# A change to a kernel

A Trainium2 kernel in Tile. Each change is traced through the code before it is run; then its result is given, and at the end why.

## The inputs

From the reference program:

~~~python
D_MODEL = 1024
BATCH = 1
SEQ = 512
DEPTH = 1
D_MIX = D_MODEL
CONV_W = D_MIX // 4
LRU_W = (D_MIX - CONV_W) // 2
GLA_V = D_MIX - CONV_W - LRU_W
CONV_K = 31
LRU_CONV_K = 4
LRU_BLOCKS = 6
LRU_BW = LRU_W // LRU_BLOCKS
LRU_C = 8.0
GLA_HEADS = 4
GLA_DV = GLA_V // GLA_HEADS
GLA_DK = GLA_DV // 2
GLA_RANK = 16
GLA_TAU = 16.0
GLA_CHUNK = 64
IN_WIDTH = 2 * CONV_W + 2 * LRU_W + 2 * GLA_HEADS * GLA_DK + GLA_V + GLA_RANK + GLA_V
N_GROUPS = 4
EXPERTS_PER_GROUP = 4
TOP_K = 2
D_EXPERT = D_MODEL // 2
EPS = 1e-6
DEPTH_2 = 2
GRID_W = 64
NA_HEADS = 8
NA_HEAD_DIM = 64
NA_WIN_ROWS = 8
NA_WIN_COLS = 16
NA_QCOL_BLOCK = NA_WIN_COLS
NA_KCOL_BLOCK = 2 * NA_WIN_COLS
SW_HEADS = 8
SW_KV_HEADS = 2
SW_HEAD_DIM = 64
SW_WINDOW = 128
SW_BLOCK = 128
REL_BUCKETS = 32
REL_MAX_DIST = 128
D_FF = 2816
N_BRANCHES = 2
NEG = -1e30
NA_WIDTH = NA_HEADS * NA_HEAD_DIM
SW_Q_WIDTH = SW_HEADS * SW_HEAD_DIM
SW_KV_WIDTH = SW_KV_HEADS * SW_HEAD_DIM
_drawn_inputs = setup_inputs
def setup_inputs(seed=0):
    out = dict(first_inputs(seed))
    for name, value in second_inputs(seed + 1).items():
        if name != "x":
            out[name + "_2"] = value
    return out
def setup_inputs(seed=0):
    import zlib
    import numpy as np
    out = dict(_drawn_inputs(seed))
    spreads = {}
    factors = {'g_mix': 6.214,
     'conv_dw_b': 7.455,
     'conv_ln_g': 8.0,
     'conv_ln_b': 8.0,
     'lru_conv_b': 6.082,
     'lru_b_a': 8.0,
     'lru_b_i': 8.0,
     'gla_b_gate': 8.0,
     'gla_norm_g': 8.0,
     'g_ffn': 5.124,
     'b_route_group': 8.0,
     'b_route_expert': 8.0,
     'mix_norm_2': 4.49,
     'b_gate_2': 8.0,
     'na_q_norm_2': 8.0,
     'na_k_norm_2': 8.0,
     'na_rpb_2': 5.418,
     'sw_q_norm_2': 8.0,
     'sw_k_norm_2': 8.0,
     'sw_sink_2': 8.0,
     't5_rel_table_2': 8.0}
    for name, (base, spread) in spreads.items():
        noise = np.random.default_rng([zlib.crc32(name.encode()), seed]).standard_normal(out[name].shape)
        drawn = base * np.exp(spread * noise) if base else spread * noise
        out[name] = __import__('jax').numpy.asarray(drawn.astype(out[name].dtype))
    for name, factor in factors.items():
        out[name] = (out[name] * factor).astype(out[name].dtype)
    return out
~~~

## The kernel

This version passes the check below. Parts that the changes do not touch are left out, as marked.

~~~python
import itertools
import math
from contextlib import ExitStack
import numpy as np
import concourse.bacc as bacc
import concourse.bass as bass
import concourse.tile as tile
from concourse import mybir
from concourse.bass_utils import run_bass_kernel_spmd
F32 = mybir.dt.float32
F32R = mybir.dt.float32r
I32 = mybir.dt.int32
AF = mybir.ActivationFunctionType
OP = mybir.AluOpType
AX = mybir.AxisListType
PSUM = bass.MemoryType.PSUM
DRAM = bass.MemoryType.DRAM
EPS = 1e-6
NEG = -1e30
P = 128
S = 512
D = 1024
KT = D // P
MT, MR, MB = 19, 3, 8
ORDER = "c0 q1 v l0 q0 r1 c1 r2 r2 r1 g r0 w l2 l1 r0 k w o"
NL = 2
FF = 22
FH = 11
def _ap(a, off, dims):
    return bass.AP(tensor=a.tensor, offset=a.offset + off, ap=[list(d) for d in dims])
class K:
    def __init__(self, ctx, tc, A):
        self.tc, self.nc, self.A = tc, tc.nc, A
        pool = lambda name, bufs, **kw: ctx.enter_context(tc.tile_pool(name=name, bufs=bufs, **kw))
        self.cpool = pool("const", 1)
        self.xpool = pool("x", 1)
        self.wpool = pool("w", 1)
        self.spool = pool("small", 4)
        self.pspool = pool("ps", 1, space=PSUM)
        self.dpool = pool("dram", 1, space=DRAM)
        self.n = 0
        nc = self.nc
        self.ident = self.const([P, P], "ident")
        nc.gpsimd.memset(self.ident, 0.0)
        nc.gpsimd.affine_select(self.ident, self.ident, pattern=[[1, P]], compare_op=OP.not_equal,
                                fill=1.0, base=0, channel_multiplier=-1)
        self.ones_d = self.const([P, 1], "ones_d")
        nc.vector.memset(self.ones_d, 1.0 / D)
        self.ones = self.const([P, P], "ones")
        nc.gpsimd.memset(self.ones, 1.0)
        self.head_ones = self.const([P, 2], "head_ones")
        nc.vector.memset(self.head_ones, 0.0)
        for i in range(2):
            nc.vector.memset(self.head_ones[64 * i:64 * i + 64, i:i + 1], 1.0 / 64)
    def nm(self, s):
        self.n += 1
# ... lines 57 to 59 left out
    def phase(self, ctx, name, tiles, raws=0):
        self.tpool = ctx.enter_context(self.tc.tile_pool(name=name, bufs=1, reuse_waits="tile"))
        self.tbufs, self.raws, self.nraw = tiles, raws, 0
        return self.tpool
    def t(self, dt=F32, name="t"):
        return self.tpool.tile([P, 512], dt, name=self.nm(name), tag="t", bufs=self.tbufs)
    def after(self, *ins):
        ctx = ExitStack()
        for i in ins:
            ctx.enter_context(self.tc.issue_after(i.ins))
        return ctx
    def xt(self, dt=F32):
        return self.xpool.tile([P, 512], dt, name=self.nm("x"), tag="x", bufs=13)
# ... lines 73 to 75 left out
    live = {}
    def free(self, tag, n=1):
        self.live[tag] -= n
    def ps(self, tag, held=False):
        if held:
            self.live[tag] = self.live.get(tag, 0) + 1
        return self.pspool.tile([P, 512], F32, name=self.nm(tag), tag=tag, bufs=self.PS[tag])
    def weights(self, src, width=2048):
        return self.convert(self.raw(src, width), width)
    def convert(self, raw, width=2048, parts=2):
        nc = self.nc
        hi = self.wpool.tile([P, 2048], F32R, name=self.nm("hi"), tag="hi", bufs=3)
        lo = self.wpool.tile([P, 2048], F32R, name=self.nm("lo"), tag="lo", bufs=3)
        for n in range(parts):
            c = slice(n * width // parts, (n + 1) * width // parts)
            nc.scalar.copy(hi[:, c], raw[:, c])
            nc.vector.tensor_tensor(lo[:, c], raw[:, c], hi[:, c].bitcast(F32), op=OP.subtract)
        return hi, lo
    def raw(self, src, width=2048):
        n = self.nraw % (3 + self.raws)
        self.nraw += 1
        pool, bufs = (self.wpool, 3) if n < 3 else (self.tpool, self.raws)
        raw = pool.tile([P, 2048], F32, name=self.nm("raw"), tag="raw", bufs=bufs)
        self.nc.sync.dma_start(raw[:, :width], src)
        return raw
    def mm3(self, out, lhs, rhs, first, last):
        mm = self.nc.tensor.matmul
        mm(out, lhsT=lhs[0], rhs=rhs[0], start=first, stop=False)
        mm(out, lhsT=lhs[0], rhs=rhs[1], start=False, stop=False)
        mm(out, lhsT=lhs[1], rhs=rhs[0], start=False, stop=last)
# ... lines 106 to 133 left out
class Interleave:
# ... lines 135 to 151 left out
    def run(self):
        k = self.k
        ok = lambda c: c[1] is None or k.live.get(c[1][0], 0) + c[1][1] <= k.PS[c[1][0]]
        while self.chains or self.fills:
# ... lines 156 to 159 left out
            elif self.fills:
                try:
                    cost = next(self.fills[0])
                except StopIteration:
                    self.fills.pop(0)
# ... lines 165 to 175 left out
def block2(k, x, l, out=None, first=None):
    nc, A = k.nc, k.A
# ... lines 178 to 184 left out
        hi, lo = [], []
# ... lines 186 to 194 left out
    def spread(y):
        ps = k.ps("pt")
# ... lines 197 to 200 left out
        nc.scalar.copy(r, ps)
        return r
    def first_scale(squares):
# ... lines 204 to 212 left out
        ps = k.ps("pt")
        for j, a in enumerate((squares[-1], gained)):
# ... lines 215 to 224 left out
        ps = k.ps("pt")
# ... lines 226 to 230 left out
    def ffn(pre, final, first=None):
# ... lines 232 to 243 left out
        else:
            hi, lo, ssum = norm_operands(k.g2[pre][:, l])
# ... lines 246 to 248 left out
        def evacuate(pg, pu, hid):
# ... lines 250 to 255 left out
            nc.scalar.copy(h, u)
            nc.vector.tensor_tensor(o, u, h.bitcast(F32), op=OP.subtract)
            hid.append((h, o))
        for half in range(2):
            hid = []
            for f in range(half * FH, (half + 1) * FH):
                whi, wlo = ready.pop(0) if ready else k.weights(gu[l, f])
                pg, pu = (k.ps("o"), k.ps("o")) if f == 2 else (k.ps("mm"), k.ps("s"))
                for i in range(KT):
# ... lines 265 to 277 left out
                    if (f, i) == (2, 0):
                        r = next(rs)
                        while todo:
                            evacuate(*todo.pop(0), hid)
# ... lines 282 to 287 left out
                if first and f == 2:
                    r1 = next(rs)
                if first and 2 < f < 3 + KT:
                    d = f - 3
                    y = k.xt()
                    nc.vector.scalar_tensor_tensor(y, x[d], first.v["g_final"][:, d:d + 1], r1, op0=OP.mult, op1=OP.mult)
                    x[d] = y
            for d in range(KT):
                whi, wlo = k.weights(dn[l, half, d], FH * P)
                ps = k.ps("mm")
# ... lines 298 to 300 left out
                y = k.xt()
# ... lines 302 to 332 left out
    def softmax_tail(p, lo, hi, nmx, sm, col):
        nc.scalar.activation(p[:, lo:hi], p[:, lo:hi], AF.Exp, bias=nmx[:, col:col + 1],
                             accum_out=sm[:, col:col + 1])
    def na_bias(h):
        raw = k.tpool.tile([P, 272], F32, name=k.nm("braw"), tag="braw", bufs=2)
        nc.gpsimd.dma_start(raw, k.na_src[l * 8 + h].rearrange("j r c n -> (j r c) n"))
        b = k.tpool.tile([P, 3, 4, 8, 8], F32, name=k.nm("bna"), tag="bna", bufs=2)
        for ty, off, order in ((0, 16, ((0, 4, 0),)), (1, 8, ((0, 1, 3), (1, 4, 0))), (2, 0, ((0, 4, 0),))):
            src = raw[:, off:off + 256].rearrange("p (r s c) -> p s r c", r=8, s=4)
# ... lines 342 to 346 left out
    def transposed(grp, evac):
        pt = k.ps("pt", True)
        for a, src in enumerate(grp):
# ... lines 350 to 352 left out
        (nc.scalar.copy if evac else nc.vector.tensor_copy)(pT[:, :w], pt[:, :w])
        k.free("pt")
        return pT
    def na_head(h, q, kk, vt, b, po, done):
# ... lines 357 to 359 left out
        for pair in range(2):
# ... lines 361 to 363 left out
            for c2 in range(2):
# ... lines 365 to 370 left out
                else:
                    g1, g2 = (4, 1) if cb == 1 else (6, 3)
                    nc.tensor.matmul(ps[:, o:o + 64], lhsT=lhs, rhs=kk[half, 64 * g1:64 * g1 + 64],
                                     start=True, stop=True)
                    nc.tensor.matmul(ps[:, o + 64:o + 256], lhsT=lhs, rhs=kk[half, 64 * g2:64 * g2 + 192],
# ... lines 376 to 410 left out
    def split(ps, view=None):
        h, o = k.t(F32R, "oh"), k.t(F32R, "ol")
        if view is None:
            nc.scalar.copy(h, ps)
            nc.vector.tensor_tensor(o, ps, h.bitcast(F32), op=OP.subtract)
        else:
            src = nat(ps)
            nc.scalar.copy(per(h), src)
            nc.vector.tensor_tensor(per(o), src, per(h.bitcast(F32)), op=OP.subtract)
        return h, o
    def sw_head(hq, q, kk, vt, po, done):
# ... lines 422 to 444 left out
        nc.scalar.activation(sk, mx, AF.Exp, bias=sink)
# ... lines 446 to 453 left out
        for c0 in range(0, len(chunks), 4):
            grp = chunks[c0:c0 + 4]
            yield "pt", 1
            pT = transposed([pp[n][:, P * j:P * j + P] for n, _, j, _ in grp], c0 != 4)
            yield 0.5, 0.9
            for a, (n, kb, j, nj) in enumerate(grp):
# ... lines 460 to 463 left out
    def mix():
        hi, lo, ssum = norm_operands(k.g2["mix"][:, l])
# ... lines 466 to 472 left out
            ps = k.ps("mm", True)
# ... lines 474 to 491 left out
        def na_ready(i):
            if ("q", i) in st and ("k", i) in st:
                bias = [na_bias(h) for h in (2 * i, 2 * i + 1)]
                il.chain(heads(i, None, None, None, ona, na_head,
                               [(h, st["q", i], st["k", i], vt, b) for h, b in zip((2 * i, 2 * i + 1), bias)], None))
# ... lines 497 to 510 left out
        def values(vn):
# ... lines 512 to 517 left out
            nc.scalar.copy(vs, pt)
# ... lines 519 to 522 left out
        def fill():
# ... lines 524 to 526 left out
                ps = k.ps("mm", True)
# ... lines 528 to 555 left out
            for n in range(2, 17):
# ... lines 557 to 559 left out
                for j in range(2):
# ... lines 561 to 576 left out
                    else:
# ... lines 578 to 580 left out
                        nc.scalar.activation(g, g, AF.Tanh, scale=0.5, bias=k.hbgate[:, l * 16 + i:l * 16 + i + 1])
# ... lines 582 to 594 left out
            ps = k.ps("mm", True)
# ... lines 596 to 602 left out
        for d in range(KT):
# ... lines 604 to 611 left out
            nc.scalar.copy(h, m)
            nc.vector.tensor_tensor(o, m, h.bitcast(F32), op=OP.subtract)
            mg.append((h, o))
        for d in range(KT):
            if d % 2 == 0:
                blk = k.weights(A["wout2"][l, d // 2])
            ps = k.ps("mm")
# ... lines 619 to 621 left out
            y = k.xt()
# ... lines 623 to 625 left out
    mix()
    ffn("ffn2", out is not None)
def block2_consts(k, first):
    nc, A = k.nc, k.A
    k.g2 = {}
    for n in ("ffn1", "mix", "ffn2"):
        k.g2[n] = k.const([P, 2, KT], "g2" + n)
        nc.sync.dma_start(k.g2[n], A["g2_" + n])
    gf = first.v["g_final"]
    k.final_g2 = k.const([P, KT], "final_g2")
    nc.vector.tensor_tensor(k.final_g2, gf, k.g2["ffn1"][:, 0], op=OP.mult)
# ... lines 637 to 645 left out
    nc.sync.dma_start(k.sink, _ap(A["sink"], 0, [[0, P], [1, 16]]))
# ... lines 647 to 654 left out
    nc.sync.dma_start(oh[:32], A["t5_onehot"])
    msk = k.t(name="t5mask")
    nc.sync.dma_start(msk[:8], _ap(A["sw_mask"], 0, [[0, 8], [1, 512]]))
    ps = k.ps("pt")
    nc.tensor.matmul(ps[:8], lhsT=tab, rhs=oh[:32], start=True, stop=True)
    vec = k.t(name="t5vec")
    nc.vector.tensor_tensor(vec[:8], ps[:8], msk[:8], op=OP.add)
    line = k.dpool.tile([8, 512], F32, name="sw_vec", tag="sw_vec")
    nc.sync.dma_start(line, vec[:8])
    k.sw_src = k.dpool.tile([8, P, 384], F32, name="sw_src", tag="sw_src")
    nc.sync.dma_start(k.sw_src, _ap(line, 127, [[512, 8], [-1, P], [1, 384]]))
def na_windows(k):
    k.na_src = k.dpool.tile([16, 2, 8, 8, 272], F32, name="na_src", tag="na_src")
    for j in range(2):
        for c in range(8):
            k.nc.gpsimd.dma_start(k.na_src[:, j, :, c, :],
                                  _ap(k.A["na_rpb"], 255 - 8 * j - c, [[544, 16], [-32, 8], [1, 272]]))
class Block1:
    def __init__(self, k, ctx):
        self.k, self.nc, self.A = k, k.nc, k.A
        nc = self.nc
        self.vec = k.const([P, VEC_W], "vec")
        nc.scalar.dma_start(self.vec, self.A["vec"])
        self.v = {n: self.vec[:, a:a + w] for n, (a, w) in VEC.items()}
    def row(self, off, n):
        t = self.k.t(name="row")
        self.nc.gpsimd.dma_start(t[:, :n], _ap(self.A["rows"], off, [[0, P], [1, n]]))
        return t
    def mix(self):
        k, nc, A, v = self.k, self.nc, self.A, self.v
        with ExitStack() as ctx:
            self._mix(k.phase(ctx, "mix", 41))
            with self.k.tc.manual_schedule(engines={mybir.EngineType.PE}):
                self.out_project()
                self.route()
    def _mix(self, pool):
        k, nc, A, v = self.k, self.nc, self.A, self.v
        il = Interleave(k)
        self.x = x = [[None, None] for _ in range(4)]
        for h in range(2):
            for t in range(4):
                x[t][h] = k.xt()
                nc.sync.dma_start(x[t][h], A["x"][P * t:P * t + P, 512 * h:512 * h + 512])
        self.moe_consts()
        wa, wi, wm = k.t(name="wa"), k.t(name="wi"), k.t(name="wm")
        nc.scalar.dma_start(wa[:, :384], A["mats"][:, 0:384])
        nc.scalar.dma_start(wi[:, :384], A["mats"][:, 384:768])
        nc.scalar.dma_start(wm[:, :416], A["mats"][:, 768:1184])
        self.wroute = wm[:, 256:416].rearrange("p (k n) -> p k n", n=20)
        cact = k.const([P, KT], "cact")
        nc.scalar.activation(cact, v["c"], AF.Silu)
        ss = k.small([P, 8], "ss", bufs=2)
        for t in range(4):
            for h in range(2):
                j = k.t(name="sq")
                nc.scalar.activation(j, x[t][h], AF.Square, accum_out=ss[:, 2 * t + h:2 * t + h + 1])
        s4 = k.small([P, 4], "s4")
        nc.vector.tensor_tensor(s4, ss[:, 0:8:2], ss[:, 1:8:2], op=OP.add)
        r = k.inv_sqrt(s4, 4, "rs", scale=1.0 / D)
        xT = []
        xn = []
        for t in range(4):
            xn.append([])
# ... lines 718 to 721 left out
        for i in range(KT):
# ... lines 723 to 726 left out
            nc.scalar.copy(o, pt)
            xT.append(o)
        acc = [k.t(name="acc") for _ in range(4)]
        for i in range(KT):
            if i < 3:
                raw = k.raw(A["ada0"][i])
            else:
                raw = k.wpool.tile([P, 2048], F32R, name=k.nm("ada"), tag=("hi", "lo")[i % 2], bufs=3).bitcast(F32)
                nc.sync.dma_start(raw, A["ada0"][i])
            for q in range(4):
                src = raw[:, 512 * q:512 * q + 512]
# ... lines 738 to 743 left out
        for j in (*range(8, 16), *range(8)):
            nc.tensor.matmul(pm[:, j:j + 1], lhsT=acc[j // 4][:, P * (j % 4):P * (j % 4) + P], rhs=k.ones[:, 0:1],
# ... lines 746 to 748 left out
        nc.scalar.copy(mod[:, 0:8], pm[:, 0:8])
        hi, lo = [], []
        for i in range(KT):
            g, b = mod[:, 8 + i:9 + i], mod[:, i:i + 1]
            h, o = k.t(F32R, "xh"), k.t(F32R, "xl")
            last_a = nc.scalar.activation(h, xT[i], AF.Identity, scale=g, bias=b)
# ... lines 755 to 773 left out
        def taps(x, w, n, bias):
            u = k.t(name="u")
            nc.vector.tensor_scalar(u, x, w[:, n - 1:n], bias, op0=OP.mult, op1=OP.add)
# ... lines 777 to 789 left out
        def conv_norm():
# ... lines 791 to 817 left out
            for i in range(2):
                nc.vector.tensor_tensor(us[i], us[i], ps, op=OP.mult)
                th, z = k.t(name="th"), k.t(name="z")
                nc.scalar.activation(th, us[i], AF.Tanh, scale=lnh[:, i:i + 1], bias=lnh[:, 2 + i:3 + i])
# ... lines 822 to 845 left out
        def lru_x(i, ps):
            x3 = k.t(name="x3")
            nc.scalar.copy(x3, ps)
# ... lines 849 to 851 left out
        def lru_y(i, ps):
            y, w, th = k.t(name="y"), k.t(name="w"), k.t(name="th")
            nc.scalar.activation(w, ps, AF.Square)
            nc.scalar.copy(y, ps)
# ... lines 856 to 861 left out
        def lru(i, xc):
# ... lines 863 to 868 left out
            ra, gi, th, a = (k.t(name="lr") for _ in range(4))
            nc.scalar.activation(ra, pa, AF.Sigmoid, bias=v["lru_b"][:, i:i + 1])
            nc.scalar.activation(gi, pi, AF.Sigmoid, bias=v["lru_b"][:, 3 + i:4 + i])
# ... lines 872 to 901 left out
        nc.gpsimd.dma_start(norm_g[:, :384], _ap(A["rows"], ROW_NORM_G, [[0, P], [1, 384]]))
        def gla_in(key, ps):
            t = k.t(name="qk")
            nc.scalar.copy(t, ps)
# ... lines 906 to 916 left out
        def gla():
# ... lines 918 to 930 left out
            for p in range(2):
                y, n = kd[p]
                nc.scalar.activation(n, n, AF.Ln, bias=1.0)
# ... lines 934 to 953 left out
            for h in range(4):
                p, hh = divmod(h, 2)
                rows = slice(64 * hh, 64 * hh + 64)
                yield "s", 1
                ps = k.ps("s", True)
                for t in range(4):
                    c = slice(P * t, P * t + P)
                    nc.tensor.matmul(ps[:, c], lhsT=ki[p][rows, c], rhs=qi[p][rows, c], start=True, stop=True)
# ... lines 962 to 972 left out
            for p in range(2):
# ... lines 974 to 978 left out
                (nc.scalar.copy if p else nc.vector.tensor_copy)(o, pt)
# ... lines 980 to 985 left out
            for p in range(2):
                yield "s", 2
                kv = [k.ps("s", True) for _ in range(2)]
                for t in range(4):
                    for par in range(2):
                        pr = slice(64 * par, 64 * par + 64)
                        for hh in range(2):
                            rows = slice(64 * hh, 64 * hh + 64)
                            h = 2 * p + hh
                            nc.tensor.matmul(kv[par][rows, 96 * t:96 * t + 96],
# ... lines 996 to 998 left out
                for c in range(7):
                    for hh in range(2):
                        rows = slice(64 * hh, 64 * hh + 64)
                        e = slice(96 * hh, 96 * hh + 96)
                        src = kv[c % 2][rows, 96 * (c // 2):96 * (c // 2) + 96]
                        if c == 0:
                            nc.vector.tensor_copy(st[rows, 0, e], src)
                        else:
                            nc.vector.scalar_tensor_tensor(st[rows, c, e], st[rows, c - 1, e], dec[p][rows, c:c + 1],
# ... lines 1008 to 1013 left out
            for t in range(4):
# ... lines 1015 to 1027 left out
                nc.scalar.copy(o[:, :384], po[:, :384])
# ... lines 1029 to 1054 left out
            ps = k.ps("mm", True)
# ... lines 1056 to 1061 left out
            ps = k.ps("mm", True)
# ... lines 1063 to 1077 left out
        def qk_in(i):
            with k.after(last_a, last_v):
                blk = k.weights(W[2 + i])
            for j, n in enumerate("qk"):
                gla_in((n, i), fm(blk, j))
                yield 5.2
        def v_in():
            blks = [k.weights(WT[i], 1536) for i in range(2)]
            for t in range(4):
                ps = tm(blks, t)
                o = k.t(name="vt")
                nc.scalar.copy(o[:, :384], ps[:, :384])
                k.free("mm")
                vt.append(o)
                yield 3.9
        def lru_in(b):
            blk = k.weights(W[4 + b])
            for j in range(2):
                n = 2 * b + j
                (lru_y if n > 2 else lru_x)(n % 3, fm(blk, j))
                yield 5.2
        def gates():
            blks = [k.weights(WT[i], 1536) for i in range(2, 4)]
            for t in range(4):
                out_gate(t, tm(blks, t))
                yield 3.9
        with k.after(last_p):
            na_windows(k)
        def consts():
            block2_consts(k, self)
            yield 0
        self.rows, self.cact = {}, cact
        parts = {"c0": conv(0), "c1": conv(1), "q0": qk_in(0), "q1": qk_in(1), "v": v_in(), "l0": lru_in(0),
                 "l1": lru_in(1), "l2": lru_in(2), "g": gates(), "k": consts(), "w": self.router(), "o": self.out_first(mixed)}
        for i, n in enumerate(("gt1", "sh2", "g2")):
            parts[f"r{i}"] = self.ada_row(n)
        step = lambda g: (yield next(g))
        for n in ORDER.split():
            il.fill(parts[n] if ORDER.split().count(n) == 1 else step(parts[n]))
        il.run()
        self.mixed = mixed
    def ada_sum(self, ps, raw, kt, stop=True):
        self.nc.tensor.matmul(ps, lhsT=self.cact[:, kt:kt + 1].to_broadcast([P, P]), rhs=raw, start=kt == 0,
                              stop=stop and kt == KT - 1)
    def ada_row(self, name):
        k, nc, A = self.k, self.nc, self.A
        s = ("gt1", "sh2", "g2").index(name)
        self.rows[name] = []
        for h in range(2):
            b = self.row((2 * s + h) * 512, 512)
            ps = k.ps("mm", True)
            for q in range(2):
                raw = k.raw(A["ada1"][2 * s + h, q])
                for i in range(4):
                    self.ada_sum(ps, raw[:, 512 * i:512 * i + 512], 4 * q + i)
            o = k.t(name="mrow")
            nc.vector.tensor_tensor(o, ps, b, op=OP.add)
            k.free("mm")
            if name == "g2":
                g = self.row(ROW_G_FFN + 512 * h, 512)
                nc.vector.scalar_tensor_tensor(o, o, 1.0, g, op0=OP.add, op1=OP.mult)
            self.rows[name].append(o)
            yield 7.0
    def gt2_row(self):
        k, nc, A = self.k, self.nc, self.A
        self.gt2 = [k.ps("s") for _ in range(2)]
        def load(n):
            raws = [k.t(name="ada") for _ in range(4)]
            for i, raw in enumerate(raws):
                nc.sync.dma_start(raw, A["ada1"][6 + n // 2, n % 2][:, 512 * i:512 * i + 512])
            return raws
        bias = k.t(name="bias"), k.t(name="bias")
        for h in range(2):
            nc.sync.dma_start(bias[h][0:1], _ap(A["rows"], (6 + h) * 512, [[1, 1], [1, 512]]))
        raws = [load(0), load(1)]
        yield
        for n in range(4):
            for i, raw in enumerate(raws.pop(0)):
                self.ada_sum(self.gt2[n // 2], raw, 4 * (n % 2) + i, False)
                if i == 3 and n < 2:
                    raws.append(load(n + 2))
                yield
            if n % 2:
                nc.tensor.matmul(self.gt2[n // 2], lhsT=k.ones[0:1, :], rhs=bias[n // 2][0:1], start=False, stop=True)
                yield
    def router(self):
        k, nc = self.k, self.nc
        line = k.dpool.tile([2, D], F32, name="row2", tag="row2")
        for j, n in enumerate(("g2", "sh2")):
            for h in range(2):
                nc.gpsimd.dma_start(line[j:j + 1, 512 * h:512 * h + 512], self.rows[n][h][0:1])
        cols = k.small([P, 2, KT], "cols", bufs=1)
        nc.gpsimd.dma_start(cols, _ap(line, 0, [[1, P], [D, 2], [P, KT]]))
        w, u = (k.t(name="wr2")[:, :160].rearrange("p (k n) -> p k n", n=20) for _ in range(2))
        wide = lambda j: cols[:, j, :, None].to_broadcast([P, KT, 20])
        nc.vector.tensor_tensor(u, self.wroute, wide(1), op=OP.mult)
        nc.vector.tensor_tensor(w, self.wroute, wide(0), op=OP.mult)
        shift = k.small([P, 20], "shift", bufs=1)
        nc.vector.tensor_reduce(shift, u.rearrange("p k n -> p n k"), axis=AX.X, op=OP.add)
        self.wroute = w
        yield 0
        ps = k.ps("o", True)
        nc.tensor.matmul(ps[:, :20], lhsT=k.ones, rhs=shift, start=True, stop=True)
        nc.vector.tensor_tensor(self.brow, self.brow, ps[:, :20], op=OP.add)
        k.free("o")
        yield 0.2
    def out_first(self, mixed):
        k = self.k
        self.out_blks = [k.weights(self.A["wout"][0, q]) for q in range(2)]
        self.out_ps = [k.ps("mm", True) for _ in range(2)]
        todo = list(range(KT))
        while todo:
            i = next((i for i in todo if mixed[i]), None)
            if i is None:
                yield None
                continue
            todo.remove(i)
            for t, ps in enumerate(self.out_ps):
                self.out_mm(ps, mixed[i], i, t, len(todo) == KT - 1, not todo)
            yield 1.3
        k.free("mm", 2)
    def out_mm(self, ps, z, i, t, first, last):
        tk, c = slice(P * t, P * t + P), slice((i % 4) * 512, (i % 4 + 1) * 512)
        self.k.mm3(ps, [a[:, tk] for a in z], [a[:, c] for a in self.out_blks[i // 4]], first, last)
    def out_project(self):
        k, nc, A, x, mixed, rows = self.k, self.nc, self.A, self.x, self.mixed, self.rows
        v = nc.vector
        ss = k.small([P, 8], "ss", bufs=2)
        self.hrows = k.dpool.tile([S, D], F32, name="moe_h", tag="moe_h")
        self.lg = k.small([P, 4, 20], "lg", bufs=1)
        part = k.small([P, 4, 20], "lgpart", bufs=1)
        pl = k.ps("o")
        self.spare = self.gt2_row()
        def turned(t, h):
            pt = k.ps("pt")
            for i in range(4):
                nc.tensor.transpose(pt[:, P * i:P * i + P], x[t][h][:, P * i:P * i + P], k.ident)
            xT = k.t(name="hT")
            nc.scalar.copy(xT, pt)
            return xT
        def logits(t, h, xT):
            ps = pl[:, 80 * h + 20 * t:80 * h + 20 * t + 20]
            for i in range(4):
                nc.tensor.matmul(ps, lhsT=xT[:, P * i:P * i + P], rhs=self.wroute[:, 4 * h + i, :], start=i == 0,
                                 stop=i == 3)
            return ps
        def norm(t):
            s1 = k.small([P, 1], "s1")
            v.tensor_tensor(s1, ss[:, 2 * t:2 * t + 1], ss[:, 2 * t + 1:2 * t + 2], op=OP.add)
            return k.inv_sqrt(s1, 1, "r1", scale=1.0 / D)
        def store(t, h, z):
            nc.gpsimd.dma_start(self.hrows[P * t:P * t + P, 512 * h:512 * h + 512], z)
        todo, xT = [], []
        for n in range(9):
            h, t = divmod(n, 4)
            if n < 2:
                ps = self.out_ps[n]
            elif n < 8:
                if t == 0:
                    self.out_blks = [k.weights(A["wout"][h, q]) for q in range(2)]
                ps = k.ps("mm")
            for i in range(KT):
                if 1 < n < 8:
                    self.out_mm(ps, mixed[i], i, t, i == 0, i == KT - 1)
                elif n == 8 and i < 3:
                    next(self.spare)
                if n == 2 and i in (2, 4) or n > 2 and i == (2 if n < 8 else 1):
                    xT.append(turned(*todo[len(xT)]))
                if n == 2 and i in (5, 7) or n > 2 and i == (5 if n < 8 else 2):
                    prev = todo.pop(0)
                    pr = logits(*prev, xT.pop(0))
# ... lines 1249 to 1255 left out
            v.tensor_tensor(m, ps, rows["gt1"][h], op=OP.mult)
# ... lines 1257 to 1259 left out
            if n == 4:
                next(self.spare)
            if n == 5:
                self.ahead = [k.raw(A["moe"][0, b]) for b in range(3)]
            if h:
                r = norm(t)
                z = [k.t(name="h2") for _ in range(2)]
                for j in range(2):
                    if t < 3:
                        v.scalar_tensor_tensor(z[j], x[t][j], r, rows["g2"][j], op0=OP.mult, op1=OP.mult)
                        nc.gpsimd.tensor_tensor(z[j], z[j], rows["sh2"][j], op=OP.add)
# ... lines 1271 to 1273 left out
        def last(j):
            for n, op in (("g2", OP.mult), ("sh2", OP.add)):
                (nc.gpsimd, v)[j].tensor_tensor(z[j], z[j], rows[n][j], op=op)
            store(3, j, z[j])
        self.last_rows = last
    def route(self):
        k, nc, A = self.k, self.nc, self.A
        v, lg = nc.vector, self.lg
        c1 = lambda n: k.small([P, 4], n, bufs=1)
        c16 = lambda n: k.small([P, 4, 4, 4], n, bufs=1)
        def spare(n):
            for _ in range(n):
                next(self.spare)
        sets = lg.rearrange("p t (g e) -> p (t g) e", e=4)
        one, other = (sets[:, :, None, :] if j else sets[:, :, :, None] for j in range(2))
        one, other = (a.to_broadcast([P, 20, 4, 4]) for a in (one, other))
        above, same = (k.t(name="set")[:, :320].rearrange("p (s a b) -> p s a b", a=4, b=4) for _ in range(2))
        place = k.small([P, 4, 5, 4], "place", bufs=1)
        v.tensor_tensor(same, other, one, op=OP.is_equal)
        v.tensor_tensor(above, other, one, op=OP.is_gt)
        v.tensor_tensor(same, same, self.earlier[:, None, :, :].to_broadcast([P, 20, 4, 4]), op=OP.mult)
        v.tensor_tensor(above, above, same, op=OP.add)
        v.tensor_reduce(place.rearrange("p t g e -> p (t g) e"), above, axis=AX.X, op=OP.add)
        goh = k.small([P, 4, 4], "goh", bufs=1)
        v.tensor_scalar(goh, place[:, :, 0, :], 0.0, None, op0=OP.is_equal)
        eo = k.small([P, 2, 4, 16], "eo", bufs=1)
        groups = lambda a: a.rearrange("p t (g e) -> p t g e", g=4)
        for j in range(2):
            v.scalar_tensor_tensor(groups(eo[:, j]), place[:, :, 1:5, :], float(j),
                                   goh[:, :, :, None].to_broadcast([P, 4, 4, 4]), op0=OP.is_equal, op1=OP.mult)
        an = k.small([P, 4, 16], "any", bufs=1)
        prefix = k.small([P, 5, 16], "prefix", bufs=1)
        v.memset(prefix[:, 0], 0.0)
        v.tensor_tensor(an, eo[:, 0], eo[:, 1], op=OP.add)
        v.tensor_copy(prefix[:, 1], an[:, 0])
        for t in range(1, 4):
            v.tensor_tensor(prefix[:, t + 1], prefix[:, t], an[:, t], op=OP.add)
        spare(5)
        pr = k.ps("o")
        nc.tensor.matmul(pr[:, :80], lhsT=k.ones, rhs=prefix.rearrange("p t e -> p (t e)"), start=True, stop=False)
        nc.tensor.matmul(pr[:, :64], lhsT=self.before, rhs=an.rearrange("p t e -> p (t e)"), start=False, stop=True)
        self.last_rows(0)
        self.last_rows(1)
        self.teo = k.small([P, 2, 4, 16], "teo", F32R, bufs=1)
        tmp = k.small([P, 2, 4, 16], "rtmp", bufs=1)
        c8 = lambda n: k.small([P, 8], n, bufs=1)
        j8 = lambda a: a.rearrange("p (j t) -> p j t", j=2)
        both = lambda a: a[:, None].to_broadcast([P, 2, 4, 16])
        self.rank, self.ebase, self.w = c8("rank"), c8("ebase8"), c8("w8")
        ranks = pr[:, :64].rearrange("p (t e) -> p t e", e=16)
        v.tensor_tensor(self.teo, eo, self.tok[:, None, :, None].to_broadcast([P, 2, 4, 16]), op=OP.mult)
        v.tensor_tensor(tmp, eo, both(ranks), op=OP.mult)
        v.tensor_reduce(j8(self.rank), tmp, axis=AX.X, op=OP.add)
        spare(1)
        self.index = self.tokens_of(self.rank)
        for _ in self.spare:
            pass
        mx = k.small([P, 1], "mx1", bufs=1)
        v.tensor_reduce(mx, pr[:, 64:80], axis=AX.X, op=OP.max)
        self.most = k.small([P, 1], "most", I32, bufs=1)
        v.tensor_copy(self.most, mx)
        first = self.first[:, None, :].to_broadcast([P, 4, 16])
        v.tensor_tensor(tmp, eo, both(first), op=OP.mult)
        v.tensor_reduce(j8(self.ebase), tmp, axis=AX.X, op=OP.add)
        m = c8("m12")
        v.tensor_tensor(tmp, eo, both(lg[:, :, 4:20]), op=OP.mult)
        v.tensor_reduce(j8(m), tmp, axis=AX.X, op=OP.add)
        gl = lg[:, :, 0:4]
        gm, ge, psel = c1("gm"), k.small([P, 4, 4], "ge", bufs=1), c1("psel")
# ... lines 1343 to 1360 left out
    def tokens_of(self, rank):
        k, nc = self.k, self.nc
        ps = k.ps("o")
# ... lines 1364 to 1370 left out
        idx = k.small([P, 16], "index", I32, bufs=4)
        nc.vector.tensor_copy(idx, ps[:, :16])
        return idx
    def gather(self, idx):
        k, nc = self.k, self.nc
        rows = k.tpool.tile([P, D], F32, name=k.nm("xg"), tag="rows", bufs=MB)
        nc.gpsimd.indirect_dma_start(out=rows, out_offset=None, in_=self.hrows,
                                     in_offset=bass.IndirectOffsetOnAxis(ap=idx, axis=0))
        return rows
    def turn(self, rows):
        k, nc = self.k, self.nc
        xe = []
        for g in range(2):
            pt = k.ps("pt")
            for i in range(4):
                nc.tensor.transpose(pt[:, P * i:P * i + P], rows[:, 512 * g + P * i:512 * g + P * i + P], k.ident)
            h, o = k.t(F32R, "xh"), k.t(F32R, "xl")
            nc.scalar.copy(h, pt)
# ... lines 1389 to 1393 left out
        pg, pu = k.ps("mm"), k.ps("s")
# ... lines 1395 to 1403 left out
    def down(self, g, weights, tags=("o", "o")):
# ... lines 1405 to 1409 left out
        nc.scalar.copy(h, pt)
# ... lines 1411 to 1416 left out
                k.mm3(po[q], (h[:, fs], o[:, fs]), weights(), f == 0, f == 3)
            if f == 1:
                yield
        yield po
    def rows_of(self, po):
        y = self.k.tpool.tile([P, D], F32, name=self.k.nm("y"), tag="rows", bufs=MB)
        for q in range(2):
            self.nc.vector.tensor_tensor(y[:, 512 * q:512 * q + 512], po[q], self.rows["gt2"][q], op=OP.mult)
        return y
    def moe(self):
        with ExitStack() as ctx:
            self.k.phase(ctx, "moe", MT, MR)
            self._moe()
    def moe_consts(self):
        k, nc = self.k, self.nc
        self.before = k.const([P, P], "before")
        nc.gpsimd.affine_select(self.before, k.ones, pattern=[[1, P]], compare_op=OP.is_gt, fill=0.0, base=0,
                                channel_multiplier=-1)
        self.slots = k.const([P, P], "slots")
        nc.gpsimd.iota(self.slots, pattern=[[1, P]], base=0, channel_multiplier=0, allow_small_or_imprecise_dtypes=True)
        self.first = k.const([P, 16], "first")
        nc.gpsimd.iota(self.first, pattern=[[P, 16]], base=0, channel_multiplier=0, allow_small_or_imprecise_dtypes=True)
        self.tok = k.const([P, 4], "tok")
        nc.gpsimd.iota(self.tok, pattern=[[P, 4]], base=0, channel_multiplier=1, allow_small_or_imprecise_dtypes=True)
        self.earlier = k.const([P, 4, 4], "earlier")
        nc.gpsimd.affine_select(self.earlier, k.ones[:, :16].rearrange("p (a b) -> p a b", a=4), pattern=[[1, 4], [-1, 4]],
                                compare_op=OP.is_gt, fill=0.0, base=0, channel_multiplier=0)
        self.brow = k.const([P, 20], "brow")
        nc.gpsimd.dma_start(self.brow, _ap(self.A["rows"], ROW_ROUTE, [[0, P], [1, 20]]))
    def _moe(self):
        k, nc, W = self.k, self.nc, self.A["moe"]
        self.rows["gt2"] = []
        for h in range(2):
            o = k.t(name="gt2")
            nc.scalar.copy(o, self.gt2[h])
            self.rows["gt2"].append(o)
        order = []
        for e in range(17):
            order += [(e, b) for b in range(4) if e < 16] + [(e - 1, b) for b in (4, 5) if e]
        raws, ready = self.ahead, []
        k.nraw = len(raws)
        todo = iter(order[len(raws):])
        def load(n):
            raws.extend(k.raw(W[b]) for b in itertools.islice(todo, n))
        def convert():
            ready.append(k.convert(raws.pop(0), parts=2))
            load(1)
        def stream():
            for n in range(len(order)):
                while len(ready) < 3 and raws:
                    convert()
                w = ready.pop(0)
                for j in range(4):
                    yield [a[:, 512 * j:512 * j + 512] for a in w]
        weights = stream().__next__
        self.y = k.dpool.tile([16 - NL, P, D], F32, name="moe_y", tag="moe_y")
        load(MR)
        convert()
        self.more()
        rows = {e: self.gather(self.index[:, e:e + 1]) for e in range(2)}
        xe, g = {0: self.turn(rows.pop(0))}, {}
        self.late, self.xT = [], []
        add = self.combine(self.rank, NL)
        def store(e, po):
            nc.gpsimd.dma_start(self.y[e], self.rows_of(po))
        for e in range(14):
            rows[e + 2] = self.gather(self.index[:, e + 2:e + 3])
            g[e] = self.gate_up(xe.pop(e), weights)
            if e < NL:
                self.late_slots(e)
            xe[e + 1] = self.turn(rows.pop(e + 1))
            if e:
                *_, po = self.down(g.pop(e - 1), weights)
                store(e - 1, po)
        self.manual = ExitStack()
        E = mybir.EngineType
        self.manual.enter_context(k.tc.manual_schedule(engines={E.PE, E.DVE, E.Activation}))
        g[14] = self.gate_up(xe.pop(14), weights)
        xe[15] = self.turn(rows.pop(15))
        d13, d14 = self.down(g.pop(13), weights), self.down(g.pop(14), weights)
        next(d13)
        next(d13)
        store(13, next(d13))
        next(d14)
        next(add)
        g[15] = self.gate_up(xe.pop(15), weights)
        d15 = self.down(g.pop(15), weights, ("mm", "s"))
        next(d14)
        next(d15)
# ... lines 1506 to 1508 left out
        for _ in add:
# ... lines 1510 to 1528 left out
    def late_rows(self, n, po):
        k, nc = self.k, self.nc
        for q in range(2):
            y, h, o = k.t(name="y"), k.t(F32R, "late"), k.t(F32R, "late")
            nc.vector.scalar_tensor_tensor(y, po[q], self.late[n][1], self.rows["gt2"][q], op0=OP.mult, op1=OP.mult)
            nc.scalar.copy(h, y)
            nc.vector.tensor_tensor(o, y, h.bitcast(F32), op=OP.subtract)
            self.late[n].append((h, o))
    def residual(self, po):
        k, nc = self.k, self.nc
        banks = []
        def late(i, n):
            c = slice(P * (i % 4), P * (i % 4) + P)
            for j, a in enumerate(self.late[n][2 + i // 4]):
                nc.tensor.matmul(banks[i], lhsT=a[:, c], rhs=self.late[n][0], start=False, stop=n == NL - 1 and j == 1,
                                 skip_group_check=True)
        def start(tiles):
            for _ in tiles:
# ... lines 1547 to 1556 left out
        for i in range(KT):
# ... lines 1558 to 1560 left out
            o = k.xt()
            (nc.scalar.copy if i % 2 else nc.vector.tensor_copy)(self.grouped(o), self.natural(banks[i]))
            self.xT.append(o)
    def combine(self, rank, late=0):
# ... lines 1565 to 1567 left out
        slot, w, i, sloti = c8("slot"), c8("wk"), c8("in"), c8("sloti", I32)
        v.tensor_scalar(slot, rank, 0.0, float(P - 1), op0=OP.max, op1=OP.min)
        v.tensor_tensor(i, slot, rank, op=OP.is_equal)
# ... lines 1571 to 1573 left out
        v.tensor_tensor(slot, slot, self.ebase, op=OP.add)
        v.tensor_tensor(slot, slot, i, op=OP.mult)
        v.tensor_copy(sloti, slot)
        y = self.y.rearrange("e p d -> (e p) d")
        def fetch(t):
            both = []
            for j in range(2):
                b = k.tpool.tile([P, D], F32, name=k.nm("yg"), tag="rows", bufs=MB)
# ... lines 1582 to 1585 left out
        def add(t, both):
            for h in range(2):
                xt = self.x[t][h]
                c = slice(512 * h, 512 * h + 512)
                for j in range(2):
                    wt = w[:, 4 * j + t:4 * j + t + 1]
                    if h==0 and t<2:
                        nc.scalar.mul(both[j][:, c], both[j][:, c], wt)
                        nc.gpsimd.tensor_tensor(xt, xt, both[j][:, c], op=OP.add)
                    else:
                        v.scalar_tensor_tensor(xt, both[j][:, c], wt, xt, op0=OP.mult, op1=OP.add)
# ... lines 1597 to 1599 left out
        for t in range(4):
            add(t, got.pop(0))
# ... lines 1602 to 1605 left out
    def more(self):
        k, nc, A, tc = self.k, self.nc, self.A, self.k.tc
        tab = k.dpool.tile([P, 16], I32, name="index", tag="index")
        more_y = k.dpool.tile([16, P, D], F32, name="more_y", tag="more_y")
        most = nc.values_load(self.most[0:1, 0:1], min_val=0, max_val=S)
        W = A["moe"]
        def weights(e):
            for b in range(6):
                for j in range(4):
                    raw, hi, lo = k.t(name="mraw"), k.t(F32R, "mhi"), k.t(F32R, "mlo")
                    nc.sync.dma_start(raw, W[bass.ds(e, 1), b].rearrange("o p n -> (o p) n")[:, 512 * j:512 * j + 512])
                    nc.scalar.copy(hi, raw)
                    nc.vector.tensor_tensor(lo, raw, hi.bitcast(F32), op=OP.subtract)
                    yield hi, lo
        with tc.If(most > P):
            first, self.y = self.y, more_y
            for b in range(1, 4):
                rank = k.small([P, 8], "rankb", bufs=1)
                nc.vector.tensor_scalar(rank, self.rank, float(-P * b), None, op0=OP.add)
                nc.gpsimd.dma_start(tab, self.tokens_of(rank))
                with tc.For_i(0, 16, 1) as e:
                    idx = k.small([P, 1], "idx1", I32, bufs=1)
                    nc.gpsimd.dma_start(idx, tab[:, bass.ds(e, 1)])
                    w = weights(e)
                    nxt = lambda: next(w)
                    *_, y = self.down(self.gate_up(self.turn(self.gather(idx)), nxt), nxt)
                    y = self.rows_of(y)
                    nc.gpsimd.dma_start(more_y[bass.ds(e, 1)].rearrange("o p n -> (o p) n"), y)
                for _ in self.combine(rank):
                    pass
            self.y = first
# ... lines 1637 to 1656 left out
def pack1(a):
# ... lines 1658 to 1661 left out
    o["ada1"] = np.ascontiguousarray(w[:, 2048:].reshape(2, 4, P, 8, 512).transpose(3, 0, 2, 1, 4)).reshape(8, 2, P, 2048)
# ... lines 1663 to 1666 left out
    slot = lambda c0, h, g: np.concatenate([c0 + 48 * h + ar(48), g])
# ... lines 1668 to 1677 left out
    for c0 in (1664, 2064):
        x = _tiles(w, c0 + ar(384))
# ... lines 1680 to 1697 left out
    o["rows"] = np.concatenate([a["b_ada"][0, 2048:], a["g_ffn"][0], a["gla_norm_g"][0], a["b_route_group"][0],
# ... lines 1699 to 1705 left out
def pack2(a):
# ... lines 1707 to 1716 left out
    for l in range(L):
# ... lines 1718 to 1721 left out
        pair = lambda c0, c1: np.stack([_tiles(w, c0), _tiles(w, c1)], 1)
# ... lines 1723 to 1729 left out
        blocks.append(np.stack([b.reshape(P, 2048) for b in bl]))
# ... lines 1731 to 1736 left out
    for n in ("ffn1", "mix", "ffn2"):
# ... lines 1738 to 1749 left out
    for ty, (cb, ks, order) in enumerate(((0, 0, (0, 1, 2, 3)), (1, 8, (3, 0, 1, 2)), (3, 32, (0, 1, 2, 3)))):
        col = 16 * cb + qc
        st = np.clip(col - 8, 0, 48)
        for s, g in enumerate(order):
# ... lines 1754 to 1765 left out
def build(tc, A, out):
    with ExitStack() as ctx:
        k = K(ctx, tc, A)
        b = Block1(k, ctx)
        b.mix()
        b.moe()
        k.phase(ctx, "block2", 41)
# ... lines 1773 to 1775 left out
def kernel(**inputs):
# ... lines 1777 to 1779 left out
    A = {n: nc.dram_tensor(f"in_{n}_dram", v.shape, mybir.dt.from_np(v.dtype), kind="ExternalInput").ap()
# ... lines 1781 to 1787 left out
~~~

## The check

Each version is built for the chip and then run in the instruction-level simulator with its race detector on. The run must end, and the outputs must be finite and agree with the reference within bounds. A version can fail by a data race, a semaphore race, a deadlock, NaN or inf, wrong values, a read of memory that it has not written, or a refusal by the build. The simulator fills memory that was never written with NaN and refuses most reads of bytes that still belong to an earlier tile. Tile gives a tile its slot at its first write; tiles of one tag take their slots in the order in which the code first writes them, while other ready work may be reordered; a deadlock over slots is found when the kernel is built. The race detector takes semaphore waits and drains, with what follows from them, as order. Queue order serves between TensorE's matmuls and transposes, except in the row-tile case below; on another engine it does not order a compute instruction's write after an earlier compute instruction's read, whatever the distance. It also counts as data races, when nothing orders them, two engines on one PSUM bank and 32-partition quadrant, reads included; two matmuls from different row tiles of one tiling mode into one bank and quadrant; and two Pool instructions in which different Q7 cores both read or both write the same 16 partitions, the cores being counted from each operand's start partition. A wait on an engine's compute instruction covers its earlier compute instructions. Most reads of SBUF or PSUM bytes last written under another tensor's name are refused, padding included.

## Change 1, to the kernel above

~~~diff
--- before.py
+++ after.py
@@ -683,7 +683,7 @@
     def mix(self):
         k, nc, A, v = self.k, self.nc, self.A, self.v
         with ExitStack() as ctx:
-            self._mix(k.phase(ctx, "mix", 41))
+            self._mix(k.phase(ctx, "mix", 38))
             with self.k.tc.manual_schedule(engines={mybir.EngineType.PE}):
                 self.out_project()
                 self.route()
~~~

### Trace

1. The diff has one hunk. `k.phase(ctx, "mix", 41)` becomes `k.phase(ctx, "mix", 38)`. `phase` stores the number in `self.tbufs`, and `t()` passes it as `bufs` for tag "t". Every [P, 512] 4-byte tile that `t()` makes in block 1's mix then shares 38 slots of 2048 bytes. No PSUM tag, semaphore, shape or index is altered. The phases "moe" (MT = 19) and "block2" (41) keep their own counts.

2. Space: 41 * 2048 = 83968 bytes become 38 * 2048 = 77824, so 6144 bytes per partition are freed. Nothing grows, so a space refusal is closed by this subtraction.

3. Values and races: can a smaller ring let one tile overwrite another? A slot passes on only after the old tile's accessors finish, and Tile generates those waits. `xT`, `acc`, `hi` and `lo` are held by handle, not by slot number. Reuse alone creates no stale read. The remaining question is whether some first write needs a slot whose holder is freed only by later code.

4. First part of `_mix`: `wa`, `wi`, `wm` take 3 slots. `sq` tiles pass at once. The transposed `xT` takes 8, `acc` 4, and `xn`, if it takes two t tiles per row block, 8. That gives 23. Later `xh` and `xl` take 16 while `xT` still holds up to 8: 16 + 8 + 3 = 27, with `acc` no longer needed after `pm`. Both counts are below 38.

5. End of mix, `out_project`: `mixed[i]` is a pair for each of 8 i, 16 tiles, read by `out_mm` until n = 7. `rows` holds gt1, sh2, g2 in two halves, 6 tiles. The router's `wr2` w holds 1. At n = 4 the first `next(self.spare)` reaches `raws = [load(0), load(1)]`, 8 tiles, plus 2 `bias`. Sum 33. With 38 slots, 5 remain for `hT`, the product `m` and the pair `h2`.

6. Do those 5 suffice? For n = 5 to 7 one `hT` is freed by `logits`, `m` by the `AF.Square` activation and the pair z by `store`. That is about four at a time, each freed without the ada tiles. At n = 8, `for i in range(KT)` calls `next(self.spare)` three times and mixed is no longer read. In `route`, `above` and `same` take 2 after the 16 mixed slots return. This stretch appears to fit, with one or two slots over.

7. The middle of `_mix` follows ORDER "c0 q1 v l0 q0 r1 c1 r2 r2 r1 g r0 w l2 l1 r0 k w o". The 16 `xh`/`xl` tiles must live until l1, nearly last, because `lru_in(1)` still projects from them. `wa` and `wi` stay for the lru gates and `wm` until `router` forms `w`; `norm_g` takes 1.

8. Around g: fixed holdings are 16 + 3 + 1 = 20. `v_in` adds 4 `vt`; r1 and r2 add 4 row tiles, giving 28. The gla chain holds two `qi`, two `ki` and two `kd`, giving 34. The four out gates bring this to 38 if all the gla operands are still live. Conv tiles and the lru values of l0 come on top. This rough sum reaches 38 before chain temporaries, so some operands must already have gone even with 41.

9. Around l2 and l1: 16 operands, `wa` and `wi` 2, five row tiles, `wr2` 1 and five finished conv and gla pairs 10 give 34. l2 adds y tiles for n = 4 and 5. Two lru results or one finished pair stay: about 37 to 38. l1 with j = 0 then calls `lru_x(2, ...)`, which writes `x3`, and the taps write `u`, while `fm(blk, 1)` still needs all 16 operands. `lru` asks for four more in `ra, gi, th, a`.

10. Is a shortage merely a wait? Tiles of one tag are first written in code order. If a chain's temporary that finds no slot stands ahead of the evacuations of all the "mm" banks in that order, and the 16 operands are freed only by a later projection that needs one of those banks, the ring cannot advance. `Interleave.run` checks only PSUM through `k.live` and `k.PS`; its visible condition has no term for t slots. Nothing printed adapts the order to 38.

11. Correction to step 9: the sum is only an estimate. The exact lifetimes in taps, lru and gla and part of the interleaving are left out, so neither 38 nor 41 can be shown to be the minimum. The Trainium skill does not say how many slots suffice.

12. Weighing: races, values and space are closed by steps 2 and 3, and the start and the output projection fit. The riskiest place is the overlap of operands, row tiles, gates and lru temporaries, estimated at or above 38. A slot deadlock found at the build is somewhat more likely than a pass, with much uncertainty because the deciding lifetimes are not printed.

Verdict before the run: it deadlocks (chance of passing: 44 in 100).

### Result

The version deadlocked.

~~~text
DeadlockException: Deadlock detected!
Tile th267_1550 (needed by I-1555, InstActivation from kernel.py::859) is waiting for a slot of tag 't' of pool 'mix' (bufs=38); all of that tag's slots are held by lr123_769, lr134_824, mh240_1455, mh243_1464, mh246_1473, mh251_1488, mh255_1498, ml241_1456, ml244_1465, ml247_1474, ml252_1489, ml256_1499, mrow142_880, mrow174_1073, mrow182_1100, mrow188_1120, mrow238_1448, w266_1549, wa9_118, wi10_119, wr2258_1509, xh62_305, xh64_310, xh66_315, xh68_320, xh70_325, xh72_330, xh74_335, xh76_340, xl63_306, xl65_311, xl67_316, xl69_321, xl71_326, xl73_331, xl75_336, xl77_341, y265_1548.
Tile mm280_1636 (needed by I-1637, InstMatmult from kernel.py::103) is waiting for a slot of tag 'mm' of pool 'ps' (bufs=2); all of that tag's slots are held by mm270_1562, mm277_1604.
Tile raw331_1935 (needed by I-1936, InstDMACopy from kernel.py::99) is waiting for a slot of tag 'raw' of pool 'w' (bufs=3); all of that tag's slots are held by raw294_1698, raw295_1704, raw328_1927.
Tile hi329_1929 (needed by I-1931, InstTensorCopy from kernel.py::91) is waiting for a slot of tag 'hi' of pool 'w' (bufs=3); all of that tag's slots are held by hi275_1598, hi305_1757, hi308_1765.
If the tiles on a line above must be live at the same time, raise bufs= for their tag or give some of them another tag.
  line 1783, in kernel: with tile.TileContext(nc) as tc:
~~~

## Why change 1 failed

Another version passed the same check. Against the failing version (the hunks that bear on the fault; 8 others are left out):

~~~diff
--- before.py
+++ after.py
@@ -683,7 +683,7 @@
     def mix(self):
         k, nc, A, v = self.k, self.nc, self.A, self.v
         with ExitStack() as ctx:
-            self._mix(k.phase(ctx, "mix", 38))
+            self._mix(k.phase(ctx, "mix", 41))
             with self.k.tc.manual_schedule(engines={mybir.EngineType.PE}):
                 self.out_project()
                 self.route()
~~~

The message comes from `k.phase(ctx, "mix", 38)`: the 38 slots of tag "t" are fewer than the tiles this order keeps alive. The printed holders are 16 `xh`/`xl`, five `mh`/`ml` pairs (10), five `mrow`, `wa`, `wi`, one `wr2`, two `lr`, one `y` and one `w`: 16 + 10 + 5 + 2 + 1 + 2 + 2 = 38. `lru_y` asks for three tiles in `y, w, th = k.t(name="y"), k.t(name="w"), k.t(name="th")`. It got `y265` and `w266`, and `th267` has no slot.

The `xh`/`xl` operands are likely waiting for later projections of `lru_in`, which read the same operands. Those are stuck too: `mm280` waits for one of two "mm" slots, held by `mm270` and `mm277`, and the weight rings "raw" and "hi" are full behind it. Tiles of one tag are first written in code order, so later evacuations cannot pass `th267`. That slot rule comes from the stated check; the holders come from the message. Which pair closes the cycle is not named.

The repair's return to `k.phase(ctx, "mix", 41)` supplies three more slots and cures the shortage, as the passing kernel's 41 did. It hides nothing from the check.

On a chip. The build stops while the instructions are being ordered, so no program exists and nothing reaches a chip.

The trace in hindsight. The forecast was right. Step 9 decided it: its base of 34 matches the printed holders, and adding two `lr`, `y` and `w` gives 38. It continued to `lru_x(2, ...)` and "four more in `ra, gi, th, a`", while the reported wait is the third tile of `lru_y`; the cause is the same ring shortage. Step 10 supplied the ordering argument, only as a conditional. Step 8 rested on left-out lifetimes. Steps 4 to 6 also guessed at unseen lifetimes. The result settles step 11's doubt about 38: too few; whether 39 or 40 would do is not run.

To carry over. When a change lowers the slot count of a shared tag, add up the long-lived tiles at the latest points where many overlap, then add every temporary of the next helper. Check whether the holders are freed only by code whose first writes come later in that tag's order.
